# A change to a kernel

A Trainium2 kernel in Tile for eight cores. Each change is traced through the code before it is run; then its result is given, and at the end why.

## The inputs

From the reference program:

~~~python
D_MODEL = 1024
BATCH = 1
SEQ = 1024
DEPTH = 2
ALPHA = (2 * DEPTH) ** 0.25
BETA = (8 * DEPTH) ** -0.25
N_EVEN = (DEPTH + 1) // 2
N_ODD = DEPTH // 2
CHUNK = 128
A_WIDTH = D_MODEL // 2
A_GROUPS = 4
A_GROUP_DIM = A_WIDTH // A_GROUPS
B_HEADS = 8
B_KV_HEADS = 2
B_HEAD_DIM = (D_MODEL // 2) // B_HEADS
CMP_STRIDE = 16
CMP_BLOCK = 2 * CMP_STRIDE
SEL_BLOCK = 64
N_SELECT = 16
WINDOW = 512
Q_BLOCK = 128
N_BUCKETS = 32
MAX_DISTANCE = 1024
CONV_WIDTH = 31
FFN_HIDDEN = ((8 * D_MODEL // 3 + 255) // 256) * 256
PROJ_WIDTH = 2 * A_WIDTH + B_HEADS * B_HEAD_DIM + 6 * B_KV_HEADS * B_HEAD_DIM + 3 * B_HEADS
NEG_INF = -1e30
FORCE = 1e9
kernel_name = "hybrid_gmlp_nsa_conformer_deepnorm"
~~~

The reference program's inputs, by name, type and shape, before any split over the cores:

~~~text
x: bfloat16 [1, 1024, 1024]
rel_bias: bfloat16 [32, 8]
hyb_w_in: bfloat16 [1, 1024, 2328]
hyb_w_out: bfloat16 [1, 1024, 1024]
gmlp_ln_g: bfloat16 [1, 512]
gmlp_ln_b: bfloat16 [1, 512]
gmlp_w_s: bfloat16 [1, 4, 128, 128]
gmlp_b_s: bfloat16 [1, 4, 128]
cmp_pe_k: bfloat16 [1, 32, 64]
cmp_w1_k: bfloat16 [1, 2048, 64]
cmp_w2_k: bfloat16 [1, 64, 64]
cmp_pe_v: bfloat16 [1, 32, 64]
cmp_w1_v: bfloat16 [1, 2048, 64]
cmp_w2_v: bfloat16 [1, 64, 64]
conv_w_in: bfloat16 [1, 1024, 2048]
conv_b_in: bfloat16 [1, 2048]
conv_dw_w: bfloat16 [1, 31, 1024]
conv_dw_b: bfloat16 [1, 1024]
conv_ln_g: bfloat16 [1, 1024]
conv_ln_b: bfloat16 [1, 1024]
conv_w_out: bfloat16 [1, 1024, 1024]
conv_b_out: bfloat16 [1, 1024]
ffn_w_gate: bfloat16 [2, 1024, 2816]
ffn_w_up: bfloat16 [2, 1024, 2816]
ffn_w_down: bfloat16 [2, 2816, 1024]
norm_mix_g: bfloat16 [2, 1024]
norm_mix_b: bfloat16 [2, 1024]
norm_ffn_g: bfloat16 [2, 1024]
norm_ffn_b: bfloat16 [2, 1024]
~~~

## The kernel

This version passes the check below. Parts that the changes do not touch are left out, as marked.

~~~python
import numpy as np
import ml_dtypes
import concourse.bass as bass
import concourse.tile as tile
from concourse import mybir
from concourse.masks import make_identity
AF = mybir.ActivationFunctionType
ALU = mybir.AluOpType
AX = mybir.AxisListType
BF = mybir.dt.bfloat16
F32 = mybir.dt.float32
P = 128
D = 1024
T = 1024
# ... lines 15 to 22 left out
L_S = 1151
L_W = 767
L_C = 2016
OFF_G, OFF_W, OFF_C = 0, L_S, L_S + L_W
L_ALL = 8 * 512
def input_shard_spec():
    return {"rel_bias": (None, ("core_a", "core_b", "hbm"))}
def _one_hot():
    starts = np.array(BUCKET_START)
    oh = np.zeros((33, L_ALL), np.float32)
    def put(off, dists, limit=None):
        for n, d in enumerate(dists):
            if d < 0 or (limit is not None and d >= limit):
                oh[32, off + n] = 1.0
            else:
                oh[np.searchsorted(starts, d, side="right") - 1, off + n] = 1.0
    put(OFF_G, 1023 - np.arange(L_S))
    put(OFF_W, 639 - np.arange(L_W), WIN)
    put(OFF_C, 992 - np.arange(L_C))
    return oh.astype(ml_dtypes.bfloat16)
def kernel(tc, ins, outs):
# ... lines 44 to 48 left out
    x = ins["x"][0]
    w_in = ins["hyb_w_in"][0]
    oh_dram = nc.inline_tensor(_one_hot(), name="bucket_onehot")
    gtab = nc.dram_tensor("gtab", [8, 512], BF)
    const = tc.alloc_tile_pool(name="const", bufs=1)
    ring = tc.alloc_tile_pool(name="ring", bufs=9)
    work = tc.alloc_tile_pool(name="work", bufs=2)
    psA = tc.alloc_tile_pool(name="psA", bufs=4, space=bass.MemoryType.PSUM)
    psT = tc.alloc_tile_pool(name="psT", bufs=2, space=bass.MemoryType.PSUM)
    sync_dep = mybir.DependencyInfo(mybir.DependencyClass.Sync, mybir.DependencyReason.DATA)
    w_dmas, hold = [], []
    def wtile(src, kt, n, depth=3):
        t = ring.tile([P, kt, n], BF, name="wt", tag="wt")
        d = nc.sync.dma_start(t[:], src)
        for h in hold:
            tc.add_manual_dep(d.ins, h.name, sync_dep, reason="leave the queues to the exchange")
        hold.clear()
        if len(w_dmas) >= depth:
            tc.add_manual_dep(d.ins, w_dmas[-depth].ins.name, sync_dep, reason="bounded prefetch depth")
        w_dmas.append(d)
        return t
    ones = const.tile([P, 512], BF, name="ones")
    nc.vector.memset(ones[:], 1.0)
    ident = const.tile([P, P], BF, name="ident")
    make_identity(nc, ident[:])
    ident_a = const.tile([P, P], BF, name="ident_a")
    nc.vector.tensor_scalar(ident_a[:], ident[:], ALPHA, None, ALU.mult)
    flip = const.tile([P, P], BF, name="flip")
    nc.gpsimd.memset(flip[:], 0.0)
    nc.gpsimd.affine_select(out=flip[:], in_=flip[:], pattern=[[1, P]], compare_op=ALU.not_equal, fill=1.0, base=-127,
                            channel_multiplier=1)
    identf = const.tile([P, P], F32, name="identf")
    nc.vector.tensor_copy(identf[:], ident[:])
    mhalf = const.tile([P, 1], F32, name="mhalf")
    nc.gpsimd.memset(mhalf[:], -0.5)
    def rsqrt_to(out, var):
        tmp = work.tile([P, 1], F32, name="rs_tmp")
        nc.vector.tensor_scalar(tmp[:], var, EPS, None, ALU.add)
        nc.gpsimd.tensor_tensor(out, tmp[:], mhalf[:], ALU.pow)
    att = tc.alloc_tile_pool(name="att", bufs=1)
    psS = tc.alloc_tile_pool(name="psS", bufs=2, space=bass.MemoryType.PSUM)
    w_in_k = w_in.rearrange("(k p) n -> p k n", p=P)
    def cols(name, layer, lo, n):
        return ins[name][layer].rearrange("(k p) n -> p k n", p=P)[:, :, lo:lo + n]
    def keep_warm(n):
        ps = psA.tile([P, 512], F32, name="psa", tag="a")
        for _ in range(n):
            nc.tensor.matmul(ps[:], ones[:, 0:P], ones[:], start=True, stop=True)
    xo = att.tile([P, D], BF, name="xo")
    nc.sync.dma_start(xo[:], x[bass.ds(pid * P, P), :])
    w_qkv = [wtile(w_in_k[:, :, 1024:1536], 8, 512)]
    early = tc.alloc_tile_pool(name="early", bufs=1)
    oh = early.tile([33, L_ALL], BF, name="oh")
    nc.sync.dma_start(oh[:], oh_dram[:, :])
    tbl = att.tile([33, 1], BF, name="tbl")
    nc.vector.memset(tbl[32:33, :], MASK)
    nc.sync.dma_start(tbl[0:32, :], ins["rel_bias"][:, :])
    w_qkv += [wtile(w_in_k[:, :, lo:lo + n], 8, n) for lo, n in ((1536, 512), (2048, 280))]
    K_S, K_W, K_C, V_C, Q_, V_S, V_W, G_, BLK = 0, 64, 128, 192, 256, 320, 385, 450, 456
    send = att.tile([P, 8, BLK], BF, name="send")
    rcv = att.tile([P, 8, BLK], BF, name="rcv")
    q_s = att.tile([P, T], BF, name="q_s")
    q_w = att.tile([P, T], BF, name="q_w")
    kcT = att.tile([P, 63], BF, name="kcT")
    v_c = att.tile([63, 65], BF, name="v_c")
    nc.gpsimd.memset(send[:, :, V_S + 64:V_S + 65], 1.0)
    nc.gpsimd.memset(send[:, :, V_W + 64:BLK], 1.0)
    nc.gpsimd.memset(q_s[64:128, :], 0.0)
    nc.gpsimd.memset(q_w[0:64, :], 0.0)
    nc.gpsimd.memset(kcT[64:128, :], 0.0)
    nc.gpsimd.memset(v_c[:, 64:65], 1.0)
    pe = att.tile([32, 2, 64], BF, name="pe")
    nc.gpsimd.dma_start(pe[:, 0, :], ins["cmp_pe_k"][0])
    nc.gpsimd.dma_start(pe[:, 1, :], ins["cmp_pe_v"][0])
    wsn = att.tile([P, 4, P], BF, name="wsn")
    nc.gpsimd.dma_start(wsn[:], ins["gmlp_w_s"][0].rearrange("g t s -> t g s"))
    prm = const.tile([72, P], BF, name="prm")
    rows = {}
    n_rows = 0
    for nm, ap in [("gmlp_b_s", ins["gmlp_b_s"][0])] + [
            (f"{nm}{layer}", ins[nm][layer].rearrange("(k p) -> k p", p=P))
            for nm, layer in (("norm_mix_g", 0), ("norm_mix_b", 0), ("norm_ffn_g", 0), ("norm_ffn_b", 0), ("conv_ln_g", 0),
                              ("conv_ln_b", 0), ("norm_mix_g", 1), ("norm_mix_b", 1))]:
        rows[nm] = n_rows
        nc.gpsimd.dma_start(prm[n_rows:n_rows + ap.shape[0], :], ap)
        n_rows += ap.shape[0]
    dwr = [const.tile([124, P], BF, name=f"dwr{i}") for i in range(2)]
    dw_rows = ins["conv_dw_w"][0].rearrange("t (k p) -> (t k) p", p=P)
    for i in range(2):
        nc.gpsimd.dma_start(dwr[i][:], dw_rows[i * 124:(i + 1) * 124, :])
# ... lines 139 to 144 stand in the diff
            nc.tensor.transpose(pt[:, k, :], src[:, k * P:(k + 1) * P], ident[:])
        return nc.vector.tensor_copy(dst, pt[:, 0:n, :])
    xoT = const.tile([P, 8, P], BF, name="xoT")
    keep_warm(6)
# ... lines 149 to 177 stand in the diff
        cc.wait_inc(recv, inc, acquire=[rcv[:]])
    for b in range(2):
        nc.sync.dma_start(gtab[b * 4:b * 4 + 4, :], gs[b][0:P:32, :])
    w1 = att.tile([P, 32, 64], BF, name="w1")
    nc.sync.dma_start(w1[0:64], ins["cmp_w1_k"][0].rearrange("(l d) o -> d l o", d=64))
    nc.sync.dma_start(w1[64:128], ins["cmp_w1_v"][0].rearrange("(l d) o -> d l o", d=64))
    gflat = gtab[:, :].flatten()
    def toeplitz(off, parts, step, n):
        a = gflat[off:off + n].unsqueeze(0).broadcast_to([parts, n])
        v = [list(p) for p in a.ap]
        v[0] = [step, parts]
# ... lines 189 to 198 stand in the diff
    kv_c = att.tile([P, T + 32], BF, name="kv_c")
    pt = psT.tile([P, 8, P], BF, name="pst", tag="t")
    nc.tensor.transpose(pt[:, 0, 0:n_rows], prm[0:n_rows, :], ident[0:n_rows, 0:n_rows])
    nc.tensor.transpose(pt[:, 1, 0:32], pe[:].rearrange("p a b -> p (a b)"), ident[0:32, 0:32])
    for i in range(2):
        nc.tensor.transpose(pt[:, 2 + i, 0:124], dwr[i][:], ident[0:124, 0:124])
    for g in range(4):
        nc.tensor.transpose(pt[:, 4 + g, :], wsn[:, g, :], ident[:])
    nc.vector.tensor_copy(prmT[:, 0:n_rows], pt[:, 0, 0:n_rows])
    nc.vector.tensor_copy(kv_c[:, T:T + 32], pt[:, 1, 0:32])
    for i in range(2):
# ... lines 210 to 215 stand in the diff
        pt = psT.tile([P, 4, P], BF, name="pst", tag="t")
# ... lines 217 to 228 stand in the diff
            nc.tensor.transpose(pt[:, i, :], rcv[:, 4 * half + i, K_S:K_S + P], ident[:])
        copy(k_T[:, 512 * half:512 * half + 512], pt[:].rearrange("p a b -> p (a b)"))
    w_uv = [None, None]
    w_uv[1] = wtile(w_in_k[:, :, 512:1024], 8, 512)
    w_uv[0] = wtile(w_in_k[:, :, 0:512], 8, 512)
    gln = att.tile([P, 2, 512], BF, name="gln")
    nc.sync.dma_start(gln[:, 0, :], ins["gmlp_ln_g"][0:1, :].broadcast_to([P, 512]))
    nc.sync.dma_start(gln[:, 1, :], ins["gmlp_ln_b"][0:1, :].broadcast_to([P, 512]))
    w_o = [wtile(cols("hyb_w_out", 0, c * 512, 512), 8, 512) for c in range(2)]
    chunks = [(c * 512, min(512, HID - c * 512)) for c in range(6)]
    o_all = const.tile([P, 8, 64], BF, name="o_all")
    early.release()
    prob = tc.alloc_tile_pool(name="prob", bufs=3)
    gate = att.tile([P, 8, 3], F32, name="gate")
    m_all = att.tile([P, 8, 2], F32, name="m_all")
    negm = att.tile([P, 8, 2], F32, name="negm")
    m_c = att.tile([P, 8], F32, name="m_c")
    BR = {"s": (0, q_s, tab_s, V_S), "w": (1, q_w, tab_w, V_W)}
    zs, prs, pTs = {}, {}, {}
    def extent(i, nm):
        lo = 0 if nm == "s" else max(0, i - 4)
        return lo, i + 1 - lo
    def logits(i):
        for nm, (b, qq, tab, _) in BR.items():
            j0, n = extent(i, nm)
            z = prob.tile([P, 8 if nm == "s" else 5, P], F32, name=f"z{nm}", tag=f"z{nm}")
            zf = z[:].rearrange("p a b -> p (a b)")
            off = (7 - i) * P if nm == "s" else (5 - n) * P
            for lo in range(0, n * P, 512):
                w = min(512, n * P - lo)
                ps = psA.tile([P, 512], F32, name="psa", tag="a")
                nc.tensor.matmul(ps[:, 0:w], qq[:, i * P:(i + 1) * P], k_T[:, j0 * P + lo:j0 * P + lo + w], start=True, stop=True)
                nc.vector.tensor_tensor_reduce(zf[:, lo:lo + w], ps[:, 0:w], tab[:, off + lo:off + lo + w], 1.0,
                                               m_all[:, i, b:b + 1] if lo else FLOOR, ALU.add, ALU.max, m_all[:, i, b:b + 1])
            zs[nm, i] = zf[:, 0:n * P]
        nc.vector.tensor_scalar(negm[:, i, :], m_all[:, i, :], -1.0, None, ALU.mult)
    def exponentials(i):
        for nm, (b, _, _, _) in BR.items():
            j0, n = extent(i, nm)
            pq = prob.tile([P, 8 if nm == "s" else 5, P], BF, name=f"p{nm}", tag=f"p{nm}")
            nc.scalar.activation(pq[:].rearrange("p a b -> p (a b)")[:, 0:n * P], zs.pop((nm, i)), AF.Exp, bias=negm[:, i, b:b + 1])
            prs[nm, i] = pq
    def turn(i):
        for nm in BR:
            j0, n = extent(i, nm)
            pt = psS.tile([P, 8, P], BF, name="ptp", tag="s")
            pq = prs.pop((nm, i))
            for j in range(n):
                nc.tensor.transpose(pt[:, j, :], pq[:, j, :], flip[:])
            pT = prob.tile([P, 8 if nm == "s" else 5, P], BF, name=f"t{nm}", tag=f"t{nm}", bufs=2)
            (nc.scalar.copy if nm == "s" else nc.vector.tensor_copy)(pT[:, 0:n, :], pt[:, 0:n, :])
            pTs[nm, i] = pT
    def weigh(i, po):
        for nm, (b, _, _, vo) in BR.items():
            j0, n = extent(i, nm)
            pT = pTs.pop((nm, i))
            for j in range(n):
                nc.tensor.matmul(po[:, i % 2, 1 + b, :], pT[:, j, :], rcv[:, j0 + j, vo:vo + 65], start=(j == 0), stop=(j == n - 1))
    def outputs(i0, po, add):
        for i in (i0, i0 + 1):
            nc.tensor.matmul(po[:, i % 2, 0, :], pcT[:, i, :], v_c[:], start=True, stop=True)
        den = work.tile([P, 2, 3], F32, name="den")
        nc.vector.tensor_scalar(den[:], po[:, :, :, 64], 1e-30, None, ALU.max)
        nc.vector.reciprocal(den[:], den[:])
        nc.vector.tensor_tensor(den[:], den[:], gate[:, i0:i0 + 2, :], ALU.mult)
# ... lines 294 to 300 stand in the diff
        if bias is None:
            nc.scalar.mul(hz[:], src, 0.5)
        else:
            nc.vector.tensor_scalar(hz[:], src, bias, 0.5, ALU.add, ALU.mult)
        nc.gpsimd.tensor_tensor(t[:], hz[:], hz[:], ALU.mult)
        nc.gpsimd.tensor_scalar(t[:], t[:], 4 * 0.044715, 1.0, ALU.mult, ALU.add)
        nc.gpsimd.tensor_tensor(t[:], t[:], hz[:], ALU.mult)
        yield
        nc.scalar.activation(t[:], t[:], AF.Tanh, scale=2 * 0.7978845608028654)
        nc.gpsimd.tensor_tensor(t[:], t[:], hz[:], ALU.mult)
        nc.gpsimd.tensor_tensor(out, t[:], hz[:], ALU.add)
        yield
    uv = [att.tile([P, 512], F32, name=f"uv{c}") for c in range(2)]
    def project_uv(c):
        ps = psT.tile([P, 512], F32, name="psu", tag="t")
        for k in range(8):
# ... lines 317 to 331 stand in the diff
            pr_ = slice(64 * half, 64 * half + 64)
# ... lines 333 to 439 stand in the diff
    psY = tc.alloc_tile_pool(name="psY", bufs=1, space=bass.MemoryType.PSUM)
    lat = tc.alloc_tile_pool(name="lat", bufs=1)
    def new_y():
        return [psY.tile([P, 512], F32, name=f"y{h}", tag=f"y{h}") for h in range(2)]
    def residual(y, xTt):
        for k in range(8):
            nc.tensor.matmul(y[k // 4][:, k % 4 * P:k % 4 * P + P], xTt[:, k, :], ident_a[:], start=(k % 4 == 0), stop=False)
    def ln_stats(y):
        st = work.tile([P, 2, 6], F32, name="st2")
        mv = work.tile([P, 2], F32, name="mv")
        rs = work.tile([P, 1], F32, name="rs")
        for h in range(2):
            nc.vector.bn_stats(st[:, h, :], y[h][:])
        nc.vector.bn_aggr(mv[:], st[:])
        rsqrt_to(rs[:], mv[:, 1:2])
        return mv, rs
    def ln_T(y, g_row, b_row, func=None):
# ... lines 457 to 462 stand in the diff
        nc.scalar.activation(xn[1][:], y[1][:], AF.Identity, bias=nmr[:], scale=rs[:])
        g0, b0 = rows[g_row], rows[b_row]
        for h in range(2):
            pt = psT.tile([P, 4, P], F32, name="ptf", tag="t")
            for k in range(4):
                nc.tensor.transpose(pt[:, k, :], xn[h][:, k * P:(k + 1) * P], identf[:])
            for k in range(4 * h, 4 * h + 4):
                g, b = prmT[:, g0 + k:g0 + k + 1], prmT[:, b0 + k:b0 + k + 1]
                if func is not None and h == 0:
# ... lines 472 to 479 stand in the diff
                nc.scalar.activation(xt[:, 4:8, :], xn[0][:].rearrange("p (k t) -> p k t", t=P), func)
        return xt
    def ffn(xt, layer, y, side=None):
        wd_src = ins["ffn_w_down"][layer].rearrange("(k p) n -> p k n", p=P)
        def down(c, hT, wd, kts):
            last = c == len(chunks) - 1
            for h, q in [(h, q) for h in range(2) for q in range(kts)] if last else [(h, q) for q in range(kts) for h in range(2)]:
                nc.tensor.matmul(y[h][:], hT[:, q, :], wd[:, q, h * 512:(h + 1) * 512],
                                 start=False, stop=(last and q == kts - 1))
# ... lines 489 to 496 stand in the diff
            pg = psA.tile([P, 512], F32, name="psa", tag="a")
            pu = psA.tile([P, 512], F32, name="psa", tag="a")
            for ps, w in ((pg, wg), (pu, wu)):
                for q in range(kts):
                    for k in range(8):
                        nc.tensor.matmul(ps[:, q * P:(q + 1) * P], w[:, k, q * P:(q + 1) * P], xt[:, k, :], start=(k == 0),
                                         stop=(k == 7))
            if c == 0:
                residual(y, xt)
            sg = lat.tile([P, 512], F32, name="sg", tag="sg", bufs=2)
            nc.scalar.activation(sg[:, 0:n], pg[:, 0:n], AF.Silu)
            hT = lat.tile([P, 4, P], BF, name="hT", tag="hT", bufs=2)
            nc.vector.tensor_tensor(hT[:, 0:kts, :], sg[:, 0:n].rearrange("p (q t) -> p q t", t=P),
                                         pu[:, 0:n].rearrange("p (q t) -> p q t", t=P), ALU.mult)
            if side:
                side(c)
            if pend:
                down(*pend)
            pend = (c, hT, wd, kts)
        down(*pend)
    y = new_y()
# ... lines 518 to 534 stand in the diff
                n = min(4, 31 - tp)
                nc.gpsimd.tensor_tensor(diag[ct][:, tp:tp + n, :], ident[:].unsqueeze(1).broadcast_to([P, n, P]),
                                            dwT[:, tp:tp + n, ct:ct + 1].broadcast_to([P, n, P]), ALU.mult)
    y = new_y()
    ffn(x1, 0, y, make_diag)
    x2 = ln_T(y, "norm_ffn_g0", "norm_ffn_b0")
# ... lines 541 to 548 stand in the diff
        pg = psA.tile([P, 4, P], F32, name="psa", tag="a")
        pa = psA.tile([P, 4, P], F32, name="psa", tag="a")
        for ps, w, off in ((pg, w_ci[2 * c], 1024 + c * 512), (pa, w_ci[2 * c + 1], c * 512)):
            for q in range(4):
                nc.tensor.matmul(ps[:, q, :], brow[:, off + q * P:off + q * P + P], ones[:, 0:P], start=True, stop=False)
                for k in range(8):
                    nc.tensor.matmul(ps[:, q, :], w[:, k, q * P:(q + 1) * P], x2[:, k, :], start=False, stop=(k == 7))
        th = lat.tile([P, 4, P], F32, name="th", tag="sg", bufs=2)
        nc.scalar.activation(th[:], pg[:], AF.Tanh, scale=0.5)
        nc.vector.scalar_tensor_tensor(hp[:, c4, 32:160], th[:], 1.0, pa[:], ALU.add, ALU.mult)
        hsend = cv.tile([P, 4, 30], BF, name=f"hsend{c}")
        nc.vector.tensor_copy(hsend[:], hp[:, c4, 130:160])
        halo = cv.tile([P, 9, 4, 30], BF, name=f"halo{c}")
        nc.gpsimd.memset(halo[:, 0], 0.0)
        hflat = halo[:].rearrange("p r k t -> p r (k t)")[:, 1:9, :]
        with tc.collective(replica_groups=groups, shared_outs=[hflat], sems=1) as cc:
            (recv,) = cc.sems
            inc = cc.remote_dma_broadcast_einops(hflat, hsend[:].rearrange("p k t -> p (k t)"), remote_sem=recv,
                                                 repeat="R p f -> S p R f")
# ... lines 568 to 574 stand in the diff
            if tp == taps[0]:
                nc.vector.tensor_scalar(acc[n][:], h_, w_, None, ALU.mult)
            else:
                nc.vector.scalar_tensor_tensor((accb if tp == taps[-1] else acc)[n][:], h_, w_, acc[n][:], ALU.mult, ALU.add)
    for h in range(2):
# ... lines 580 to 590 stand in the diff
    for h in range(2):
        nc.tensor.matmul(y[h][:], ones[:, 0:P], brow[:, 2 * D + h * 512:2 * D + h * 512 + 512], start=False,
                         stop=False)
    for h in range(2):
        for k in range(8):
            nc.tensor.matmul(y[h][:], sT[:, k, :], w_co[h][:, k, :], start=False, stop=(k == 7))
    x3 = ln_T(y, "norm_mix_g1", "norm_mix_b1")
    cv.release()
    fin = tc.alloc_tile_pool(name="fin", bufs=1)
    gbf = fin.tile([P, 2, D], BF, name="gbf")
    y = new_y()
    ffn(x3, 1, y)
    for j, nm in enumerate(("norm_ffn_g", "norm_ffn_b")):
        nc.sync.dma_start(gbf[:, j, :], ins[nm][1:2, :].broadcast_to([P, D]))
    mv, rs = ln_stats(y)
    zf = fin.tile([P, D], F32, name="zf")
    mine = fin.tile([P, D], BF, name="mine")
    every = fin.tile([P, 8, D], BF, name="every")
    for h in range(2):
        hs = slice(h * 512, h * 512 + 512)
        nc.vector.scalar_tensor_tensor(zf[:, hs], y[h][:], mv[:, 0:1], gbf[:, 0, hs], ALU.subtract, ALU.mult)
        nc.vector.scalar_tensor_tensor(mine[:, hs], zf[:, hs], rs[:], gbf[:, 1, hs], ALU.mult, ALU.add)
    with tc.collective(replica_groups=groups, shared_outs=[every[:]], sems=1) as cc:
        (recv,) = cc.sems
        inc = cc.remote_dma_broadcast_einops(every[:], mine[:], remote_sem=recv, repeat="R p f -> S p R f")
        cc.wait_inc(recv, inc, acquire=[every[:]])
    nc.sync.dma_start(outs[0][0].rearrange("(r p) f -> p r f", p=P), every[:])
    order.__exit__(None, None, None)
    for pl in (fin, lat, psY, psT, psA, work, ring, const):
        pl.release()
~~~

## The check

Each version is built for the chip and then run in the instruction-level simulator with its race detector on. The run must end, and the outputs must be finite and agree with the reference within bounds. A version can fail by a data race, a semaphore race, a deadlock, NaN or inf, wrong values, a read of memory that it has not written, or a refusal by the build. The simulator fills memory that was never written with NaN and refuses most reads of bytes that still belong to an earlier tile. Tile gives a tile its slot at its first write; tiles of one tag take their slots in the order in which the code first writes them, while other ready work may be reordered; a deadlock over slots is found when the kernel is built. The race detector takes semaphore waits and drains, with what follows from them, as order. Queue order serves between TensorE's matmuls and transposes, except in the row-tile case below; on another engine it does not order a compute instruction's write after an earlier compute instruction's read, whatever the distance. It also counts as data races, when nothing orders them, two engines on one PSUM bank and 32-partition quadrant, reads included; two matmuls from different row tiles of one tiling mode into one bank and quadrant; and two Pool instructions in which different Q7 cores both read or both write the same 16 partitions, the cores being counted from each operand's start partition. A wait on an engine's compute instruction covers its earlier compute instructions. Most reads of SBUF or PSUM bytes last written under another tensor's name are refused, padding included.

## Change 1, to the kernel above

~~~diff
--- before.py
+++ after.py
@@ -139,6 +139,10 @@
     w2 = att.tile([P, 64], BF, name="w2")
     nc.gpsimd.dma_start(w2[0:64, :], ins["cmp_w2_k"][0])
     nc.gpsimd.dma_start(w2[64:128, :], ins["cmp_w2_v"][0])
+    brow = const.tile([P, 4 * D], BF, name="brow")
+    nc.vector.memset(brow[:], 0.0)
+    for nm, o, n in (("conv_b_in", 0, 2 * D), ("conv_b_out", 2 * D, D), ("conv_dw_b", 3 * D, D)):
+        nc.gpsimd.dma_start(brow[0:1, o:o + n], ins[nm][:, :])
     def transpose_into(dst, src, n):
         pt = psT.tile([P, 8, P], BF, name="pst", tag="t")
         for k in range(n):
@@ -149,29 +153,32 @@
     transpose_into(xoT[:], xo, 8)
     keep_warm(4)
     gs = [att.tile([P, 512], BF, name=f"gs{b}") for b in range(2)]
-    for c, n in ((0, 512), (1, 512), (2, 280)):
+    ps = psA.tile([P, 512], F32, name="psa", tag="a")
+    for k in range(8):
+        nc.tensor.matmul(ps[:], xoT[:, k, :], w_qkv[0][:, k, :], start=(k == 0), stop=(k == 7))
+    nc.vector.tensor_scalar(send[:, :, Q_:Q_ + 64], ps[:].rearrange("p (s d) -> p s d", s=8), 0.125, None, ALU.mult)
+    for b in range(2):
         ps = psA.tile([P, 512], F32, name="psa", tag="a")
-        for k in range(8):
-            nc.tensor.matmul(ps[:, 0:n], xoT[:, k, :], w_qkv[c][:, k, :], start=(k == 0), stop=(k == 7))
-        if c == 0:
-            nc.vector.tensor_scalar(send[:, :, Q_:Q_ + 64], ps[:].rearrange("p (s d) -> p s d", s=8), 0.125, None, ALU.mult)
-            for b in range(2):
-                ps = psA.tile([P, 512], F32, name="psa", tag="a")
-                for r in range(4):
-                    cc_ = b * 4 + r
-                    nc.tensor.matmul(ps[32 * r:32 * r + 32, :], tbl[:].broadcast_to([33, 32]), oh[:, cc_ * 512:(cc_ + 1) * 512],
-                                     start=True, stop=True, tile_position=(0, 32 * r))
-                (nc.scalar.copy if b else nc.vector.tensor_copy)(gs[b][:], ps[:])
-        else:
-            for q, off in enumerate((K_C, V_C, K_S, V_S) if c == 1 else (K_W, V_W)):
-                dst = send[:, :, off:off + 64].rearrange("p (g s) d -> p g s d", g=2)
-                src = ps[:, q * P:(q + 1) * P].rearrange("p (g d) -> p g d", g=2).unsqueeze(2).broadcast_to([P, 2, 4, 64])
-                if q % 2:
-                    nc.vector.tensor_copy(dst, src)
-                else:
-                    nc.scalar.copy(dst, src)
-        if c == 2:
-            nc.vector.tensor_copy(send[:, :, G_:G_ + 3], ps[:, 256:280].rearrange("p (s d) -> p s d", s=8))
+        for r in range(4):
+            c = b * 4 + r
+            nc.tensor.matmul(ps[32 * r:32 * r + 32, :], tbl[:].broadcast_to([33, 32]), oh[:, c * 512:(c + 1) * 512], start=True,
+                             stop=True, tile_position=(0, 32 * r))
+        (nc.scalar.copy if b else nc.vector.tensor_copy)(gs[b][:], ps[:])
+    def kv_cols(w, los, width, dests, copy):
+        ps = psA.tile([P, 512], F32, name="psa", tag="a")
+        for j, lo in enumerate(los):
+            for k in range(8):
+                nc.tensor.matmul(ps[:, j * P:j * P + width], xoT[:, k, :], w[:, k, lo:lo + width], start=(k == 0), stop=(k == 7))
+        for j, off in enumerate(dests):
+            last = copy(send[:, :, off:off + 64].rearrange("p (g s) d -> p g s d", g=2),
+                        ps[:, j * P:(j + 1) * P].rearrange("p (g d) -> p g d", g=2).unsqueeze(2).broadcast_to([P, 2, 4, 64]))
+        return ps
+    kv_cols(w_qkv[1], (0, 256), P, (K_C, K_S), nc.scalar.copy)
+    kv_cols(w_qkv[1], (128, 384), P, (V_C, V_S), nc.vector.tensor_copy)
+    kv_cols(w_qkv[2], (0,), P, (K_W,), nc.scalar.copy)
+    ps = kv_cols(w_qkv[2], (128,), 152, (V_W,), nc.vector.tensor_copy)
+    sent = nc.vector.tensor_copy(send[:, :, G_:G_ + 3], ps[:, 128:152].rearrange("p (s d) -> p s d", s=8))
+    hold.append(sent.ins)
     with tc.collective(replica_groups=groups, shared_outs=[rcv[:]], sems=1) as cc:
         (recv,) = cc.sems
         inc = cc.remote_dma_broadcast_einops(rcv[:], send[:], remote_sem=recv, rearrange="R p S f -> S p R f")
@@ -189,10 +196,11 @@
         return bass.AP(tensor=a.tensor, offset=a.offset, ap=v)
     tab_s = att.tile([P, T], BF, name="tab_s")
     tab_w = att.tile([P, 640], BF, name="tab_w")
-    tab_c = att.tile([63, T], BF, name="tab_c")
+    tab_c = att.tile([P, T], BF, name="tab_c")
+    nc.gpsimd.memset(tab_c[64:128, :], 0.0)
     nc.sync.dma_start(tab_s[:], toeplitz(OFF_G, P, 1, T))
     nc.sync.dma_start(tab_w[:], toeplitz(OFF_W, P, 1, 640))
-    nc.sync.dma_start(tab_c[:], toeplitz(OFF_C, 63, 16, T))
+    nc.sync.dma_start(tab_c[0:64, :], toeplitz(OFF_C, 64, 16, T))
     prmT = const.tile([P, 72], F32, name="prmT")
     dwT = const.tile([P, 31, 8], F32, name="dwT")
     wsT = att.tile([P, 4, P], BF, name="wsT")
@@ -210,6 +218,8 @@
         nc.vector.tensor_scalar(dwT[:].rearrange("p t k -> p (t k)")[:, i * 124:(i + 1) * 124], pt[:, 2 + i, 0:124], 0.5, None,
                                 ALU.mult)
     nc.vector.tensor_copy(wsT[:], pt[:, 4:8, :])
+    nc.gpsimd.affine_select(out=wsT[:], in_=wsT[:], pattern=[[0, 4], [1, P]], compare_op=ALU.is_ge, fill=0.0, base=0,
+                            channel_multiplier=-1)
     keep_warm(6)
     k_T = att.tile([P, T], BF, name="k_T")
     def queries(lo):
@@ -217,12 +227,11 @@
         for i in range(4):
             nc.tensor.transpose(pt[0:64, i, :], rcv[:, lo + i, Q_:Q_ + 64], flip[:], tile_position=(0, 0))
         for i in range(4):
-            t_ = nc.tensor.transpose(pt[64:128, i, :], rcv[:, lo + i, Q_:Q_ + 64], flip[:], tile_position=(0, 64))
+            nc.tensor.transpose(pt[64:128, i, :], rcv[:, lo + i, Q_:Q_ + 64], flip[:], tile_position=(0, 64))
         cs = slice(lo * P, lo * P + 512)
         nc.vector.tensor_copy(q_s[0:64, cs], pt[0:64].rearrange("p a b -> p (a b)"))
         nc.scalar.copy(q_w[64:128, cs], pt[64:128].rearrange("p a b -> p (a b)"))
-        return t_
-    hold.append(queries(4).ins)
+    queries(4)
     for half, copy in ((0, nc.vector.tensor_copy), (1, nc.scalar.copy)):
         pt = psT.tile([P, 4, P], BF, name="pst", tag="t")
         for i in range(4):
@@ -294,7 +303,7 @@
         br = work.tile([P, 2, 3, 64], F32, name="br")
         nc.vector.tensor_tensor(br[:], po[:, :, :, 0:64], den[:].unsqueeze(3).broadcast_to([P, 2, 3, 64]), ALU.mult)
         add.tensor_tensor(br[:, :, 0, :], br[:, :, 0, :], br[:, :, 1, :], ALU.add)
-        add.tensor_tensor(o_all[:, i0:i0 + 2, :], br[:, :, 0, :], br[:, :, 2, :], ALU.add)
+        return add.tensor_tensor(o_all[:, i0:i0 + 2, :], br[:, :, 0, :], br[:, :, 2, :], ALU.add)
     def gelu(out, src, n, bias=None):
         hz = work.tile([P, n], F32, name=f"hz_{n}")
         t = work.tile([P, n], F32, name=f"gt_{n}")
@@ -317,15 +326,12 @@
             nc.tensor.matmul(ps[:], xoT[:, k, :], w_uv[c][:, k, :], start=(k == 0), stop=(k == 7))
         return gelu(uv[c][:], ps[:], 512)
     logits(7)
-    nc.scalar.activation(gate[:], rcv[:, :, G_:G_ + 3], AF.Tanh, scale=0.5)
-    nc.vector.tensor_scalar(gate[:], gate[:], 0.5, 0.5, ALU.mult, ALU.add)
     pt = psT.tile([P, 8, P], BF, name="pst", tag="t")
     for i in range(8):
         nc.tensor.transpose(pt[:, i, :], rcv[:, i, K_C:K_C + P], ident[:])
     nc.scalar.copy(kv_c[:, 0:T], pt[:].rearrange("p a b -> p (a b)"))
-    queries(0)
+    logits(6)
     exponentials(7)
-    logits(6)
     ps = psT.tile([P, 512], F32, name="psu", tag="t")
     for l in range(32):
         for half in range(2):
@@ -333,107 +339,106 @@
             nc.tensor.matmul(ps[pr_, 0:65], w1[pr_, l, :], kv_c[pr_, l:l + 1025:16], start=(l == 0), stop=(l == 31),
                              tile_position=(64 * half, 64 * half))
     cb = att.tile([P, 1], F32, name="cb")
-    nc.vector.tensor_copy(cb[:], ps[:, 64:65])
     h1 = att.tile([P, 63], BF, name="h1")
-    act_h1 = gelu(h1[:], ps[:, 0:63], 63, cb[:])
+    pcmp = ps
+    logits(5)
+    exponentials(6)
+    turn(7)
+    nc.vector.tensor_copy(cb[:], pcmp[:, 64:65])
+    act_h1 = gelu(h1[:], pcmp[:, 0:63], 63, cb[:])
     next(act_h1)
+    nc.scalar.activation(gate[:], rcv[:, :, G_:G_ + 3], AF.Tanh, scale=0.5)
+    nc.vector.tensor_scalar(gate[:], gate[:], 0.5, 0.5, ALU.mult, ALU.add)
+    queries(0)
     act_v = project_uv(1)
-    exponentials(6)
     next(act_h1)
-    next(act_v)
-    logits(5)
-    turn(7)
+    logits(4)
+    exponentials(5)
+    turn(6)
+    po76 = psT.tile([P, 2, 3, 65], F32, name="po", tag="t")
+    weigh(7, po76)
     ps = psT.tile([P, 512], F32, name="psu", tag="t")
     nc.tensor.matmul(ps[0:64, 0:63], w2[0:64, :], h1[0:64, :], start=True, stop=True)
     ps2 = psA.tile([P, 512], F32, name="psa", tag="a")
     nc.tensor.matmul(ps2[0:63, 0:64], h1[64:128, :], w2[64:128, :], start=True, stop=True)
     nc.vector.tensor_copy(kcT[0:64, :], ps[0:64, 0:63])
     nc.vector.tensor_copy(v_c[:, 0:64], ps2[0:63, 0:64])
-    exponentials(5)
     next(act_v)
-    logits(4)
-    turn(6)
-    po = psT.tile([P, 2, 3, 65], F32, name="po", tag="t")
-    weigh(7, po)
-    psc = psT.tile([P, 8, 64], F32, name="psu", tag="t")
+    logits(3)
+    exponentials(4)
+    turn(5)
+    weigh(6, po76)
+    psc = psA.tile([P, 8, 64], F32, name="psa", tag="a")
     for i in range(8):
         nc.tensor.matmul(psc[:, i, 0:63], q_s[:, i * P:(i + 1) * P], kcT[:], start=True, stop=False)
-        nc.tensor.matmul(psc[:, i, 0:63], tab_c[:, (7 - i) * P:(8 - i) * P], ident[0:63, 0:63], start=False, stop=True)
+        nc.tensor.matmul(psc[:, i, 0:63], tab_c[:, (7 - i) * P:(8 - i) * P], ident[:, 0:63], start=False, stop=True)
+    act_u = project_uv(0)
+    next(act_v, None)
+    logits(2)
+    exponentials(3)
+    turn(4)
     nc.vector.tensor_reduce(m_c[:], psc[:, :, 0:63], AX.X, ALU.max)
     nc.vector.tensor_scalar(m_c[:], m_c[:], FLOOR, -1.0, ALU.max, ALU.mult)
     zc = att.tile([P, 8, 63], F32, name="zcmp")
     nc.vector.tensor_tensor(zc[:], psc[:, :, 0:63], m_c[:].unsqueeze(2).broadcast_to([P, 8, 63]), ALU.add)
-    exponentials(4)
-    pc = att.tile([P, 8, 64], BF, name="pc")
-    nc.scalar.activation(pc[:, :, 0:63], zc[:], AF.Exp)
-    logits(3)
-    turn(5)
-    weigh(6, po)
-    pt = psS.tile([P, 8, P], BF, name="ptp", tag="s")
-    for i in range(8):
-        nc.tensor.transpose(pt[0:63, i, :], pc[:, i, 0:63], flip[:])
-    pcT = att.tile([63, 8, P], BF, name="pcT")
-    nc.scalar.copy(pcT[:], pt[0:63])
-    exponentials(3)
+    po54 = psT.tile([P, 2, 3, 65], F32, name="po", tag="t")
+    weigh(5, po54)
     st = work.tile([P, 6], F32, name="st1")
     mv = work.tile([P, 2], F32, name="mv")
     rs = work.tile([P, 1], F32, name="rs")
     nc.vector.bn_stats(st[:], uv[1][:])
     nc.vector.bn_aggr(mv[:], st[:])
     rsqrt_to(rs[:], mv[:, 1:2])
+    logits(1)
+    exponentials(2)
+    turn(3)
+    pc = att.tile([P, 8, 64], BF, name="pc")
+    nc.scalar.activation(pc[:, :, 0:63], zc[:], AF.Exp)
     vf = att.tile([P, 512], F32, name="vf")
     vz = att.tile([P, 512], BF, name="vz")
-    nc.gpsimd.tensor_scalar(vf[:], uv[1][:], mv[:, 0:1], rs[:], ALU.subtract, ALU.mult)
-    nc.gpsimd.affine_select(out=wsT[:], in_=wsT[:], pattern=[[0, 4], [1, P]], compare_op=ALU.is_ge, fill=0.0, base=0,
-                            channel_multiplier=-1)
-    logits(2)
-    turn(4)
-    po2 = psT.tile([P, 2, 3, 65], F32, name="po", tag="t")
-    weigh(5, po2)
-    outputs(6, po, nc.gpsimd)
-    exponentials(2)
+    nc.vector.tensor_scalar(vf[:], uv[1][:], mv[:, 0:1], rs[:], ALU.subtract, ALU.mult)
     nc.gpsimd.tensor_tensor(vf[:], vf[:], gln[:, 0, :], ALU.mult)
     nc.gpsimd.tensor_tensor(vz[:], vf[:], gln[:, 1, :], ALU.add)
-    logits(1)
-    turn(3)
-    weigh(4, po2)
-    outputs(4, po2, nc.gpsimd)
-    exponentials(1)
-    act_u = project_uv(0)
+    weigh(4, po54)
     next(act_u)
     logits(0)
+    exponentials(1)
     turn(2)
-    po = psT.tile([P, 2, 3, 65], F32, name="po", tag="t")
-    weigh(3, po)
+    pt = psS.tile([P, 8, P], BF, name="ptp", tag="s")
+    for i in range(8):
+        nc.tensor.transpose(pt[0:63, i, :], pc[:, i, 0:63], flip[:])
+    pcT = att.tile([63, 8, P], BF, name="pcT")
+    nc.scalar.copy(pcT[:], pt[0:63])
+    next(act_u)
     exponentials(0)
     turn(1)
-    weigh(2, po)
-    outputs(2, po, nc.vector)
-    po2 = psT.tile([P, 2, 3, 65], F32, name="po", tag="t")
+    outputs(6, po76, nc.gpsimd)
+    outputs(4, po54, nc.gpsimd)
+    po32 = psT.tile([P, 2, 3, 65], F32, name="po", tag="t")
+    weigh(3, po32)
     turn(0)
-    weigh(1, po2)
-    weigh(0, po2)
-    outputs(0, po2, nc.vector)
-    next(act_u)
-    brow = const.tile([P, 4 * D], BF, name="brow")
+    weigh(2, po32)
+    outputs(2, po32, nc.vector)
+    ps = psA.tile([P, 512], F32, name="psa", tag="a")
+    for g in range(4):
+        nc.tensor.matmul(ps[:, g * P:(g + 1) * P], wsT[:, g, :], vz[:, g * P:(g + 1) * P], start=True, stop=True)
+    po10 = psT.tile([P, 2, 3, 65], F32, name="po", tag="t")
+    weigh(1, po10)
+    weigh(0, po10)
+    hold.append(outputs(0, po10, nc.vector).ins)
+    cat = att.tile([P, 512], BF, name="cat")
+    r0 = rows["gmlp_b_s"]
+    for g in range(4):
+        gs_ = slice(g * P, (g + 1) * P)
+        nc.vector.scalar_tensor_tensor(cat[:, gs_], ps[:, gs_], prmT[:, r0 + g:r0 + g + 1], uv[0][:, gs_], ALU.add, ALU.mult)
+    keep_warm(6)
+    catT = const.tile([P, 8, P], BF, name="catT")
+    transpose_into(catT[:, 0:4, :], cat, 4)
     b_all = const.tile([P, 8, 64], BF, name="b_all")
     with tc.collective(replica_groups=groups, shared_outs=[b_all[:]], sems=1) as cc:
         (recv,) = cc.sems
         inc = cc.remote_dma_broadcast_einops(b_all[:], o_all[:], remote_sem=recv, rearrange="R p S f -> S p R f")
         cc.wait_inc(recv, inc, acquire=[b_all[:]])
-    nc.gpsimd.memset(brow[:], 0.0)
-    for nm, o, n in (("conv_b_in", 0, 2 * D), ("conv_b_out", 2 * D, D), ("conv_dw_b", 3 * D, D)):
-        nc.gpsimd.dma_start(brow[0:1, o:o + n], ins[nm][:, :])
-    ps = psA.tile([P, 512], F32, name="psa", tag="a")
-    for g in range(4):
-        nc.tensor.matmul(ps[:, g * P:(g + 1) * P], wsT[:, g, :], vz[:, g * P:(g + 1) * P], start=True, stop=True)
-    cat = att.tile([P, 512], BF, name="cat")
-    r0 = rows["gmlp_b_s"]
-    for g in range(4):
-        gs_ = slice(g * P, (g + 1) * P)
-        nc.vector.scalar_tensor_tensor(cat[:, gs_], ps[:, gs_], prmT[:, r0 + g:r0 + g + 1], uv[0][:, gs_], ALU.add, ALU.mult)
-    catT = const.tile([P, 8, P], BF, name="catT")
-    transpose_into(catT[:, 0:4, :], cat, 4)
     prob.release()
     psS.release()
     att.release()
@@ -457,6 +462,7 @@
         mv, rs = ln_stats(y)
         nmr = work.tile([P, 1], F32, name="nmr")
         nc.vector.scalar_tensor_tensor(nmr[:], mv[:, 0:1], -1.0, rs[:], ALU.mult, ALU.mult)
+        keep_warm(8)
         xn = [lat.tile([P, 512], F32, name=f"xn{h}", tag=f"xn{h}") for h in range(2)]
         xt = lat.tile([P, 8, P], BF, name="xt", tag="xt", bufs=2)
         nc.vector.tensor_scalar(xn[0][:], y[0][:], mv[:, 0:1], rs[:], ALU.subtract, ALU.mult)
@@ -472,8 +478,8 @@
                     nc.scalar.activation(xt[:, k, :], pt[:, k % 4, :], func, bias=b, scale=g)
                 elif func is not None:
                     nc.vector.tensor_scalar(xn[0][:, k % 4 * P:k % 4 * P + P], pt[:, k % 4, :], g, b, ALU.mult, ALU.add)
-                elif k % 2 == 0:
-                    nc.vector.tensor_scalar(xt[:, k, :], pt[:, k % 4, :], g, b, ALU.mult, ALU.add)
+                elif h == 0:
+                    nc.vector.scalar_tensor_tensor(xt[:, k, :], pt[:, k % 4, :], g, b.broadcast_to([P, P]), ALU.mult, ALU.add)
                 else:
                     nc.scalar.activation(xt[:, k, :], pt[:, k % 4, :], AF.Identity, bias=b, scale=g)
             if func is not None and h == 1:
@@ -489,8 +495,6 @@
         pend = None
         for c, (lo, n) in enumerate(chunks):
             kts = n // P
-            if c == 1 and layer == 0:
-                hold.append(arrived.ins)
             wg = wtile(cols("ffn_w_gate", layer, lo, n), 8, n)
             wu = wtile(cols("ffn_w_up", layer, lo, n), 8, n)
             wd = wtile(wd_src[:, c * 4:c * 4 + kts, :], kts, D)
@@ -518,17 +522,17 @@
     residual(y, xoT)
     for k0 in (0, 4):
         if k0:
-            arrived = transpose_into(catT[:, 4:8, :], b_all[:].rearrange("p h d -> p (h d)"), 4)
+            transpose_into(catT[:, 4:8, :], b_all[:].rearrange("p h d -> p (h d)"), 4)
         for h in range(2):
             for k in range(k0, k0 + 4):
                 nc.tensor.matmul(y[h][:], catT[:, k, :], w_o[h][:, k, :], start=False, stop=(k == 7))
     x1 = ln_T(y, "norm_mix_g0", "norm_mix_b0")
     cv = tc.alloc_tile_pool(name="cv", bufs=1)
     diag = {ct: cv.tile([P, 31, P], BF, name=f"dg{ct}") for ct in range(1, 8)}
-    dve_diag = [(1, tp) for tp in range(14, 31)] + [(ct, tp) for ct in (2, 3, 4) for tp in range(31)]
+    dve_diag = [(ct, tp) for ct in (1, 2, 3, 4) for tp in range(31)]
     pool_diag = [(ct, tp) for ct in (5, 6, 7) for tp in range(0, 31, 4)]
     def make_diag(c):
-        for ct, tp in dve_diag[19 * c:19 * c + 19]:
+        for ct, tp in dve_diag[21 * c:21 * c + 21]:
             nc.vector.tensor_scalar(diag[ct][:, tp, :], ident[:], dwT[:, tp, ct:ct + 1], None, ALU.mult)
         if c == 0:
             for ct, tp in pool_diag:
@@ -541,8 +545,8 @@
     w_ci = [wtile(cols("conv_w_in", 0, c * 512, 512), 8, 512) for c in (2, 0, 3, 1)]
     w_co = [wtile(cols("conv_w_out", 0, c * 512, 512), 8, 512) for c in range(2)]
     hp = cv.tile([P, 8, 160], BF, name="hp")
-    acc = [cv.tile([P, P], F32, name=f"acc{n}") for n in range(2)]
-    accb = [cv.tile([P, P], BF, name=f"accb{n}") for n in range(2)]
+    acc = [cv.tile([P, P], F32, name=f"acc{n}") for n in range(1)]
+    accb = [cv.tile([P, P], BF, name=f"accb{n}") for n in range(1)]
     yc = new_y()
     for c in range(2):
         c4 = slice(4 * c, 4 * c + 4)
@@ -568,7 +572,7 @@
             cc.wait_inc(recv, inc, acquire=[hflat])
         hc = nc.gpsimd.tensor_copy(hp[:, c4, 2:32], halo[:, bass.ds(pid, 1), :, :].rearrange("p o k t -> p (o k) t"))
     hold.append(hc.ins)
-    shares = [(0, range(0, 31)), (1, range(0, 14))]
+    shares = [(0, range(0, 31))]
     for n, (ct, taps) in enumerate(shares):
         for tp in taps:
             h_, w_ = hp[:, ct, 2 + tp:130 + tp], dwT[:, tp, ct:ct + 1]
@@ -580,11 +584,11 @@
         nc.tensor.matmul(yc[h][:], ones[:, 0:P], brow[:, 3 * D + h * 512:3 * D + h * 512 + 512], start=True,
                          stop=False)
     for ct in (1, 2, 3, 4, 5, 6, 7):
-        for tp in range(14 if ct == 1 else 0, 31):
+        for tp in range(31):
             nc.tensor.matmul(yc[ct // 4][:, ct % 4 * P:ct % 4 * P + P], hp[:, ct, 2 + tp:130 + tp], diag[ct][:, tp, :], start=False,
                              stop=(ct == 7 and tp == 30))
     for n, (ct, _) in enumerate(shares):
-        nc.tensor.matmul(yc[0][:, ct * P:(ct + 1) * P], accb[n][:], ident[:], start=False, stop=(n == 1))
+        nc.tensor.matmul(yc[0][:, ct * P:(ct + 1) * P], accb[n][:], ident[:], start=False, stop=True)
     sT = ln_T(yc, "conv_ln_g0", "conv_ln_b0", AF.Silu)
     y = new_y()
     residual(y, x2)
~~~

### Trace

1. The diff, in order.
- `brow` (const, 8 KiB per partition) is created early. Its memset is now `nc.vector`, followed by three Pool DMAs.
- The projection loop becomes a Q block, two `gs` blocks and four `kv_cols` calls (psA tag "a"). `hold` receives `sent`.
- `tab_c` goes from 63 to 128 rows: a Pool memset on 64:128, a 64-row DMA.
- `affine_select` on `wsT` moves up. `queries` no longer returns. `outputs` returns its last instruction.
- The attention section is reordered (psT "t" 2 slots, psA "a" 4, psS "s" 2, prob tags). `psc` moves to psA, `vf` to Vector.
- `hold` receives `outputs(0)`. The gMLP block and `catT` go before the second exchange.
- `ln_T` gains `keep_warm(8)` and a `scalar_tensor_tensor`. `arrived` is gone.
- `dve_diag` becomes 4×31 taps, 21 per chunk; `acc`/`accb` have one element; the conv shares and loops match.

2. `brow`. The memset fills all 4096 columns, then the DMAs write row 0 at 0:2048, 2048:3072 and 3072:4096. Tile orders write after write, across Vector and the Pool queue too. The tile was already in `const`. No new peak arises.

3. `kv_cols` columns. `w_qkv[1]` held K_C, V_C, K_S, V_S at 0, 128, 256, 384. The new calls take (0, 256) for K_C, K_S and (128, 384) for V_C, V_S. `w_qkv[2]` is 280 wide: `lo=0` gives K_W, and `lo=128, width=152` ends at 280, with V_W in ps 0:128 and gates in 128:152. Each group of eight matmuls ends before the next `start=True`; the Trainium skill's PSUM page says that flag clears bits, not data, so the first 128 columns survive. Each of these banks is read by one engine only. All of `send` is written: 449:456 by the memset, then 450:453 by `sent`.

4. Does `hold.append(sent.ins)` close a cycle? The next `wtile` is `w_uv[1]`. `sent` needs only work written earlier, such as the `w_qkv` loads and `xoT`. No cycle. The second hold makes the first `ffn` `wg` load wait for `outputs(0)`, which needs `rcv`, `pcT` and prob tiles, no later weight. The seven earlier ring tiles leave two of nine slots. `arrived` has no remaining use.

5. `tab_c`. Rows 0:64 come by DMA and 64:128 by memset, so every row is written. Row 63 reads `gflat` from 1918 + 63·16 = 2926 to 3949, inside 4096. Its last 16 elements lie past `L_C`, where the one-hot columns are all zero, so `gs` holds 0 there, finite. In `ident[:, 0:63]` rows 63 to 127 are zero, so the extra rows add 0·finite. The result equals the old K = 63 product, and K agrees on both operands at 128. No other Pool instruction writes `tab_c`.

6. Values read in the new order. `queries(4)` covers columns 512:1024, used by `logits(7)` to `logits(4)`; `queries(0)` stands before `logits(3)` and `psc`. `act_h1`, `act_v` and `act_u` each get two `next` calls, and a gelu writes `out` before its second yield: `h1` before the `w2` matmuls, `uv[1]` before `bn_stats`, `uv[0]` before `cat`. `pcT` and `v_c` precede every `outputs`. `pcmp` keeps the tile when `ps` is rebound. `gate` precedes `outputs`.

7. psT "t", two slots, first writes from `logits(7)` on: kv transposes A, pcmp B, queries C, psu(1) D, po76 E, `w2` result F, psu(0) G, po54 H, po32, po10, catT. C takes A's slot. D takes B's, freed by the `cb` copy and the `hz` read. E takes C's. F needs D's, as E lives until `outputs(6)`. D's reader, `nc.scalar.mul(hz...)`, is written after F. Does it depend on F? It needs D and an `hz_512` slot (two, first use), so no.

8. G takes F's slot after the `kcT` copy. H, first written by `weigh(5, po54)`, needs G's slot, whose reader is the first `next(act_u)`, written after `weigh(4)`. In strict code order on ScalarE, `turn(3)`'s copy stands ahead of that reader and itself needs t5's slot, freed by `weigh(5)`; that would be a circle. But the reader has no data dependency on `turn(3)`: it needs G and the second `hz_512` slot. Tile may reorder other ready work, so it goes first, and H then opens. Different tags, so the first-write order is kept. No dependency cycle remains.

9. The prob "ts"/"tw" tags, `bufs=2`. t7, t6, `weigh(7)`, t5, `weigh(6)`, t4, `weigh(5)`, t3, `weigh(4)`, t2, then `turn(1)` before `weigh(3)`: t1 needs t3's slot. `weigh(3, po32)` needs E's slot, freed by `outputs(6)`, which needs `pcT`, `v_c`, `gate`, `den` and `br`. Does any need t1? `pcT`'s psS tile precedes `turn(1)`'s and needs only `turn(2)`'s psS tiles drained. t2 waits for `weigh(4)`, which waits on H, closed in step 8. None needs t1, so the Vector and Scalar copies of `turn(1)` wait while `outputs(6)` and `weigh(3)` go first. It hangs only if the scheduler held code order on an engine, which it does not.

10. Remaining slots. z tags hold at most two live tiles of three; p tags likewise (`p1`, `p0` at `exponentials(0)`). psA: `psc` waits for its reduce while `logits(2)` takes two more of four, and the reduce does not depend on those. The gMLP `ps` stays until `cat`, while `keep_warm(6)` uses another slot. catT takes po32's slot after `outputs(2)`.

11. PSUM hazards. `ps` and `ps2` of the `w2` step use row tiles 0 and 64 but separate banks. pcmp's halves use quadrants 0–1 and 2–3. In each `po` bank the groups finish one after another, and `outputs` adds its single-matmul groups last, so no partial sum loses its bits. `psc[:, i]` opens and closes before i+1.

12. Operands. `scalar_tensor_tensor(xt, pt, g, b.broadcast_to([P, P]))` has one PSUM input and one SBUF input at partition 0, inside the one-PSUM-input limit; the arithmetic is pt·g + b, with bf16 output in SBUF. k = 0..3 go to Vector and 4..7 to ScalarE, separate `pt` tiles. `vf` uses two fp32 pointer scalars on Vector, same dtype. `add.tensor_tensor` on Pool touches only SBUF. `keep_warm(8)` writes a psA tile nobody reads; release follows its matmuls, and later tiles there are also K = 128.

13. Conv. Conv. Pool fills ct 5–7. The loop over ct 1..7 with 31 taps reads written diagonals. ct 0 runs taps 0..30 into `acc[0]`, the last into `accb[0]`; the matmul adds it at `yc[0][:, 0:128]` with `stop=True`. No index reaches element 1.

14. Weighing. No fault stands. The riskiest new access is the first write of `po54` together with t1 ahead of the releases that free their slots; it closes because `nc.scalar.mul(hz[:], src, 0.5)` does not depend on `po54`, nor `weigh(3, po32)` on t1. The remaining risk is a slot deadlock at build, or an effect of a left-out line. The forecast is a pass.

Verdict before the run: it passes the check (chance of passing: 83 in 100).

### Result

The version deadlocked.

~~~text
concourse.bass_interp.DeadlockException: Deadlock detected!
Tile po_740 (needed by I-741, InstMatmult from kernel.py::295) is waiting for a slot of tag 't' of pool 'psT' (bufs=2); all of that tag's slots are held by po_610, psu_695.
If the tiles on a line above must be live at the same time, raise bufs= for their tag or give some of them another tag.
Core 0, ins I-742, InstMatmult from kernel.py::295 deadlocked waiting for instruction I-741, InstMatmult from kernel.py::295 to start in instruction I-742
Core 0, ins I-743, InstMatmult from kernel.py::295 deadlocked waiting for instruction I-742, InstMatmult from kernel.py::295 to start in instruction I-743
Core 0, ins I-749, InstMatmult from kernel.py::295 deadlocked waiting for instruction I-748, InstMatmult from kernels/tile_own_2
~~~

## Trying a fix

`po_740` is `po54`; I-741 is the first matmul of `weigh(5, po54)`. `po_610` is `po76`, live until `outputs(6)`; `psu_695` is the tile of `project_uv(0)`. Its only reader, the `nc.scalar.mul` in the first `next(act_u)`, follows `turn(3)`. That ScalarE copy needs the `ts` slot of turn 5, freed by `weigh(5)`. The moved `next(act_u)` closes the circle if engines keep code order, likely set up in a left-out line, since `order.__exit__` is printed. The last line is cut. The reader must precede `weigh(5)`. In the same way, `turn(1)` on Vector waits for `weigh(3, po32)`, which waits for the `po76` slot, freed by `outputs(6)` behind `turn(1)`. Moving the reader and `turn(1)` cures both without more PSUM.

~~~diff
--- before.py
+++ after.py
@@ -382,4 +382,5 @@
     zc = att.tile([P, 8, 63], F32, name="zcmp")
     nc.vector.tensor_tensor(zc[:], psc[:, :, 0:63], m_c[:].unsqueeze(2).broadcast_to([P, 8, 63]), ALU.add)
+    next(act_u)
     po54 = psT.tile([P, 2, 3, 65], F32, name="po", tag="t")
     weigh(5, po54)
@@ -401,5 +402,4 @@
     nc.gpsimd.tensor_tensor(vz[:], vf[:], gln[:, 1, :], ALU.add)
     weigh(4, po54)
-    next(act_u)
     logits(0)
     exponentials(1)
@@ -412,9 +412,9 @@
     next(act_u)
     exponentials(0)
-    turn(1)
     outputs(6, po76, nc.gpsimd)
     outputs(4, po54, nc.gpsimd)
     po32 = psT.tile([P, 2, 3, 65], F32, name="po", tag="t")
     weigh(3, po32)
+    turn(1)
     turn(0)
     weigh(2, po32)
~~~

In strict code order `psu_695` is read before `po54` opens, and `turn(3)` comes after `weigh(5)`. `outputs(6)` frees `po76` before `weigh(3)`, which frees the slots of `turn(1)`; `turn(0)` waits only for `weigh(2)`, into a tile already open. The second `hz_512` slot is free, at most three `p` tiles live, and no space is added. A left-out line or a later fault that the deadlock hid remains the risk, so a pass is likely. Chance of passing: 85 in 100.

The patched version passed the check.

The run confirms that the four edits together remove the deadlock at build; none was tested alone, and the patched version was not run on a chip. Code order per engine was a guess at a left-out line that the run does not prove. The patch cures the fault and keeps the change's slots and tiles. It gives up having `turn(1)` ahead of `outputs(6, po76, nc.gpsimd)`, and the later place of the first `next(act_u)`. "The reader must precede `weigh(5)`" asked for more than the circle does: in code order a place between `weigh(5, po54)` and `turn(3)` would also leave no ScalarE instruction that waits for `weigh(5)` ahead of the reader. That place was not run.

## Why change 1 failed

Two rules decide the case. A tag's slot must be free before its next tile's first write, as the message says. Where engines keep code order, a reader that frees a slot must also not stand, in code order on its engine, behind an instruction that waits for what the blocked write leads to. The second is the order that the failure and the pass bear out; no printed line states it.

Before the change, `next(act_u)` stood directly behind `project_uv(0)`, and each `outputs` call whose tile had to go stood before the next `turn` that could wait for it.

On a chip. The build stops while the instructions are being ordered, so no program exists and nothing reaches a chip.

The trace in hindsight. Step 8 went wrong. It found the circle and dismissed it with "Tile may reorder other ready work, so it goes first". "May" was read as "will", and nothing printed promised that a later ScalarE instruction overtakes one that waits. The code showed the risk in three places: `bufs=2` on `pT`, `psT` with `bufs=2`, and `next(act_u)` after two uses of `po54`.

Step 9 repeats the assumption for `turn(1)` before `outputs(6)`, on VectorE. Its closing claim that the scheduler does not hold code order on an engine has no source. The message does not report that second circle, and no run showed it alone; the patched version has `outputs(6)` and `weigh(3)` ahead of `turn(1)`. Step 14 rests its pass on both. Step 7's D and F closed differently: between F's write and D's reader stand only another matmul and two Vector copies, and nothing on ScalarE.

To carry over. When a change reorders tiles of a tag with few slots, write each tile's last reader, a generator's reader at its `next`, against the next tile's first write. A circle that closes in code order on one engine should not be dismissed because the scheduler may reorder.
